# A change to a kernel

A Trainium2 kernel in raw Bass. Each change is traced through the code before it is run; then its result is given, and at the end why.

## The inputs

From the reference program:

~~~python
D_MODEL = 1024
BATCH = 1
SEQ = 512
DEPTH = 1
N_META = 16
ATT_HEADS = 4
ATT_HEAD_DIM = 64
ATT_V_DIM = 2 * ATT_HEAD_DIM
REC_HEADS = 4
REC_DK = 128
REC_DV = 128
ATT_WIDTH = ATT_HEADS * ATT_V_DIM
REC_WIDTH = REC_HEADS * REC_DV
MIX_WIDTH = ATT_WIDTH + REC_WIDTH
COL_SIZES = (
    ATT_HEADS * 2 * ATT_HEAD_DIM,
    ATT_HEADS * 2 * ATT_HEAD_DIM,
    ATT_WIDTH,
    REC_HEADS * REC_DK,
    REC_HEADS * REC_DK,
    REC_WIDTH,
    REC_WIDTH,
)
IN_COLS = sum(COL_SIZES)
SPLIT_POINTS = tuple(int(v) for v in np.cumsum(COL_SIZES)[:-1])
Q_BLOCK = 128
REC_CHUNK = 64
ROPE_THETA = 10000.0
PEER_HEADS = 8
PEER_QUERY_DIM = 256
N_KEYS = 128
N_EXPERTS = N_KEYS * N_KEYS
PEER_TOPK = 16
PEER_BLOCK = 128
EPS = 1e-6
DEPTH_2 = 4
N_MIXERS = 3
EXPAND = 2
D_INNER = EXPAND * D_MODEL
POOL_WINDOWS = (2, 4, 8, 16)
N_POOL_GROUPS = len(POOL_WINDOWS)
POOL_GROUP = D_INNER // N_POOL_GROUPS
CONV_WIDTH = 3
N_HEADS = 16
QK_NOPE_DIM = 128
QK_ROPE_DIM = 64
Q_LORA_RANK = 384
def setup_inputs(seed=0):
    out = dict(first_inputs(seed))
    for name, value in second_inputs(seed + 1).items():
        if name != "x":
            out[name + "_2"] = value
    return out
def setup_inputs(seed=0):
    import zlib
    import numpy as np
    out = dict(_drawn_inputs(seed))
    spreads = {}
    factors = {'diff_lambda_k2': 4.173,
     'pool_norm_2': 2.777,
     'pool_scale_2': 3.941,
     'conv_norm_2': 2.79,
     'mla_norm_2': 8.0,
     'mla_q_norm_2': 8.0,
     'mla_kv_norm_2': 8.0,
     'final_norm_2': 2.795}
    for name, (base, spread) in spreads.items():
        noise = np.random.default_rng([zlib.crc32(name.encode()), seed]).standard_normal(out[name].shape)
        drawn = base * np.exp(spread * noise) if base else spread * noise
        out[name] = __import__('jax').numpy.asarray(drawn.astype(out[name].dtype))
    for name, factor in factors.items():
        out[name] = (out[name] * factor).astype(out[name].dtype)
    return out
~~~

## The kernel

This version passes the check below. Parts that the changes do not touch are left out, as marked.

~~~python
import math
from contextlib import ExitStack
import numpy as np
import concourse.bass as bass
from concourse import mybir
F32 = mybir.dt.float32
F32R = mybir.dt.float32r
I32 = mybir.dt.int32
U32 = mybir.dt.uint32
ALU = mybir.AluOpType
ACT = mybir.ActivationFunctionType
AX_X = mybir.AxisListType.X
P = 128
D = 1024
KD = D // P
T = 512
TT = T // P
M = 16
TM = T + M
# ... lines 20 to 29 left out
KI = DI // P
WINDOWS = (2, 4, 8, 16)
MLA_HEADS = 16
QL, KL = 3, 2
MLA_SCALE = (128 + 64) ** -0.5
COLUMNS = 53200
STAGE = 64
AHEAD = 11
PER_STAGE = 10
TAIL = KEYS - AHEAD * TT - PER_STAGE * 8
RING = 4
# ... lines 41 to 47 stand in the diff
    for name, n in parts:
        out[name] = at
        at += n
    return out, at
SLAB_AT, N_FIRST = _starts(_FIRST, 0)
# ... lines 53 to 56 left out
BY_VECTOR = ("pin0", "pgrp0", "pout0", "cin", "cout", "pin1", "pgrp1", "pout1")
# ... lines 58 to 65 left out
            counts[slab] = n[who]
            if who:
                vector.add(slab)
    return counts, vector
LOW_N, VECTOR_SLABS = _low_counts()
# ... lines 71 to 77 stand in the diff
    for name, n in _FIRST + _SECOND:
        s0, t0 = SLAB_AT[name], TILE_AT[name]
        for i in range(n):
            if name == "av":
                t = i if i < 3 else 4
# ... lines 83 to 86 left out
            elif name.startswith(("wo", "wq")) or name in ("ak", "aq", "rf", "rq", "rg", "cin", "mz", "mlat") or name.startswith("pin"):
                t = i
            elif name in ("cout", "mout") or name.startswith("pout"):
# ... lines 90 to 92 left out
            elif name == "mqr":
                t = (8 * i + 7) // 3
            elif name == "mhead":
# ... lines 96 to 104 left out
NORMS = (("mix", 8), ("att", HEADS), ("rec", HEADS), ("ffn", 8), ("fin1", 8), ("pool0", 8), ("conv", 8), ("mla", 8), ("qlat", 3), ("kvlat", 2), ("pool1", 8), ("fin2", 8))
NORM_I = {name: i for i, (name, _) in enumerate(NORMS)}
NORM_K = dict(NORMS)
NORM_AT, _ = _starts(NORMS, 0)
STREAMED = ("ffn", "fin1", "conv", "mla", "pool1", "fin2")
SPLIT_AT, _ = _starts([(name, n) for name, n in NORMS if name in ("mix", "ffn", "pool0", "conv", "mla", "qlat", "kvlat", "pool1")], 0)
# ... lines 111 to 122 left out
class Steps:
# ... lines 124 to 129 left out
    def wait(self, n=None):
        self.eng.wait_ge(self.sem, at(self.n if n is None else n, self.i, self.per))
# ... lines 132 to 137 left out
def build(nc, a):
    with ExitStack() as ctx:
        psA = ctx.enter_context(nc.psum_tensor("ring_banks", [P, 4, 512], F32))
        psB = ctx.enter_context(nc.psum_tensor("work_banks", [P, 4, 512], F32))
# ... lines 142 to 157 left out
        hT = region("hT", KD, T)
        xn = region("xn", KD, T)
# ... lines 160 to 165 left out
        sq = region("sq", 2, TM)
        ms = region("ms", TM)
        rt = region("rt", TM)
# ... lines 169 to 177 left out
        def pcol(name, i=0, n=1):
            c = PAR_AT[name] + i
            return par[:, c:c + n]
# ... lines 181 to 280 left out
        mz = region("mz", KI, T)
        mz_lo = rounded("mz_lo", "mz", KI, T)
        lat = region("lat", QL + KL + 1, T)
        lat_hi = rounded("lat_hi", "lat", QL + KL, T)
        latn = region("latn", QL + KL, T)
# ... lines 286 to 311 left out
        xsc = sem("normed_scaled")
        xhi = sem("normed_hi_ready")
# ... lines 314 to 322 left out
        out_ = sem("tile_taken")
        sqr = sem("square_ready")
        squ = sem("square_summed")
        tot = sem("streamed_squares_summed")
        msr = sem("mean_square_ready")
        rtr = sem("root_ready")
        xnr = sem("normed_ready")
# ... lines 330 to 398 left out
        s_out = sem("output_written")
# ... lines 400 to 413 left out
        def _(sp):
            def load_slab(src, s, j, i=None):
                if s >= RING:
                    step = 0 if i is None else FREED[s] - FREED[s - RING]
                    sp.wait_ge(done, at(FREED[s - RING], i, step))
                piece = src[j] if i is None else src[bass.ds(i * RING + j, 1)].rearrange("o p n -> p (o n)")
                sp.dma_start(slot[s % RING], piece.rearrange("p (k m) -> p k m", k=8)).then_inc(loaded[s % RING], 16)
# ... lines 421 to 440 left out
            sp.dma_start(hT, a["xT"]).then_inc(s_in, 16)
            sp.dma_start(hM, a["metaT"]).then_inc(s_in, 16)
            sp.dma_start(const, a["const"]).then_inc(s_in, 16)
            sp.dma_start(par, a["par"]).then_inc(s_in, 16)
            layer("ak", 4)
            sp.dma_start(cosA, a["cosA"]).then_inc(s_tab, 16)
            sp.dma_start(sinA, a["sinA"]).then_inc(s_tab, 16)
            for name, n in _FIRST[1:]:
                layer(name, n)
                if name == "rf":
                    sp.wait_ge(xm_l, 1)
                    sp.dma_start(reset, a["reset"]).then_inc(s_tab3, 16)
                if name == "rq":
                    sp.wait_ge(s_rope, 2 * HEADS)
                    sp.dma_start(lgm, a["levels"]).then_inc(s_tab3, 16)
            for s in range(U_AT, U_AT + RING):
                load_slab(a["u"], s, s - U_AT)
            def next_u(u, i=None):
                s = U_AT + RING + u
                if u < KEYS - RING:
                    sp.wait_ge(done, at(FREED[s - RING], i, 4))
                    piece = a["u"][s - U_AT] if i is None else a["u"][bass.ds(i * 4 + (s - U_AT), 1)].rearrange("o p n -> (o p) n")
                    sp.dma_start(slot[s % RING], piece.rearrange("p (k m) -> p k m", k=8)).then_inc(loaded[s % RING], 16)
                sp.wait_ge(out_, at(TILE_AT["hid"] + u + 1, i, 4))
                dst = a["early"][u] if i is None else a["early"][bass.ds(i * 4 + u, 1)].rearrange("o p t -> (o p) t")
                sp.dma_start(dst, early[u % 4]).then_inc(p_hw[u % 4], 16)
# ... lines 467 to 469 left out
            for t in range(T // STAGE):
                for r in range(PER_STAGE):
                    next_u(AHEAD * TT + PER_STAGE * t + r)
                if t == 0:
                    sp.wait_ge(p_tc, TT)
                    sp.dma_start(vbuf[0], a["v"][0].rearrange("p (j d) -> p j d", j=4)).then_inc(p_v[0], 16)
                sp.wait_ge(p_st, STAGE // 4 * (t + 1))
# ... lines 477 to 479 left out
            def group(g, b, gi):
                vsrc = a["v"][g] if gi is None else a["v"][bass.ds(gi * 2 + g, 1)].rearrange("o p n -> (o p) n")
                gsrc = a["gates"][g] if gi is None else a["gates"][bass.ds(gi * 2 + g, 1)].rearrange("o i t n -> (o i) t n")
                if gi is not None:
                    sp.wait_ge(p_y, gi * 2 + (g - 1))
                sp.dma_start(gbuf[:, b].rearrange("p t r n -> p t (r n)"), gsrc).then_inc(p_g[b], 16)
                esrc = a["early"][4 * g:4 * g + 4] if gi is None else a["early"][bass.ds(gi * 8 + 4 * g, 4)]
                sp.dma_start(ge[:, b], esrc.rearrange("r p t -> p r t")).then_inc(p_hl[b], 16)
                if g:
                    sp.dma_start(vbuf[b], vsrc.rearrange("p (j d) -> p j d", j=4)).then_inc(p_v[b], 16)
            for b in range(2):
                sp.wait_ge(p_gw[b], T // STAGE // 2 * 2 * 16)
# ... lines 492 to 495 left out
            for b in range(4):
                sp.wait_ge(p_hw[b], KEYS // 4 * 16)
            with sp.Fori(0, 15) as i:
# ... lines 499 to 502 left out
            sp.wait_ge(xnr, NORM_AT["pool0"])
            sp.dma_start(rcnt, a["counts"]).then_inc(s_tab2, 16)
            for name, n in _SECOND:
                layer(name, n, first=name != "pin0")
                if name == "cout":
                    sp.wait_ge(done, TILE_AT["cout"] + 8)
                    sp.dma_start(posi.bitcast(I32), a["positions"]).then_inc(s_tab2, 16)
# ... lines 510 to 518 stand in the diff
            pool.wait_ge(s_ones, 1)
            def split_slab(s, i=None):
                pool.wait_ge(whr, at(slab_n(s), i, RING))
                w_hi, w_lo = slab(s)
                pool.tensor_tensor(w_lo, slot[s % RING], w_hi.bitcast(F32), ALU.subtract).then_inc(split, 1)
            def split_slabs(s0, n):
                with pool.Fori(0, n // RING) as i:
                    for r in range(RING):
                        split_slab(s0 + r, i)
                for s in range(s0 + n // RING * RING, s0 + n):
                    split_slab(s)
# ... lines 530 to 534 left out
            split_slabs(0, SLAB_AT["ri"])
            pool.wait_ge(s_rope, 2 * HEADS)
            pool.memset(pairT, 0.0).then_inc(g_z, 1)
            split_slabs(SLAB_AT["ri"], SLAB_AT["wo"] - SLAB_AT["ri"])
            pool.wait_ge(g_x, 1)
            pool.tensor_tensor(kd, kd, kk, ALU.mult).then_inc(g_q, 1)
            pool.wait_ge(g_x, 3)
            pool.tensor_tensor(qd, qd, q_rec, ALU.mult).then_inc(g_q, 1)
            split_slabs(SLAB_AT["wo"], SLAB_AT["sk"] - SLAB_AT["wo"])
            split_slabs(U_AT, KEYS)
# ... lines 545 to 551 stand in the diff
                n, k0, kn = NORM_I[name], NORM_AT[name], NORM_K[name]
                if n:
                    pe.wait_ge(msr, n)
                if name in STREAMED:
                    pe.wait_ge(squ, k0 + kn)
                    pe.matmul(psB[:, 3, :], ones, newt[:, 0:T], start=True, stop=True).then_inc(tot, 1)
                    return
                for k in range(kn):
                    pe.wait_ge(sqr, k0 + k + 1)
                    if meta:
                        pe.matmul(psB[:, 2, 0:M], ones, sq[:, (k0 + k) % 2, T:TM], start=(k == 0), stop=(k == kn - 1))
                    pe.matmul(psB[:, 3, :], ones, sq[:, (k0 + k) % 2, 0:T],
                              start=(k == 0), stop=(k == kn - 1)).then_inc(squ, 1)
            def norm_heads(name, keys=False):
                pe.wait_ge(msr, NORM_I[name])
                for h in range(HEADS):
                    k = NORM_AT[name] + h
                    if keys and h == HEADS - 1:
                        pe.wait_ge(g_k, HEADS)
                    pe.wait_ge(sqr, k + 1)
                    pe.matmul(psB[:, h, :], ones, sq[:, k % 2, 0:T], start=True, stop=True).then_inc(squ, 1)
            def free_bank(t, i=None, per=0):
                if t >= RING:
                    pe.wait_ge(out_, at(t - RING + 1, i, per))
                return psA[:, t % RING, :]
            def project8(name, n, x=(xh, xlo), meta=False, between=None, fresh=None):
                s0, t0 = SLAB_AT[name], TILE_AT[name]
                def tiles(r0, count, i, first=0):
                    for r in range(r0, r0 + count):
                        slab_in(pe, s0 + first + r, i)
                        free_bank(t0 + first + r, i, 4)
                    for k in range(8):
                        if fresh and count == 2:
                            pe.wait_ge(fresh[0], fresh[1] + k + 1)
                        for r in range(r0, r0 + count):
                            w = pick(slab(s0 + r), k)
                            if meta and k == 7:
                                pe.wait_ge(xm_l, 1)
                                for km in range(8):
                                    product(pe, psB[:, r, 0:M], pick(slab(s0 + r), km), pick((xmh, xmlo), km), km == 0, km == 7)
# ... lines 592 to 604 stand in the diff
                            tiles(r, 1, i, first)
            def project16(name, x, ready, base=0):
                s0, t0 = SLAB_AT[name], TILE_AT[name]
                with pe.Fori(0, 2) as i:
                    for r in range(4):
                        bank = free_bank(t0 + r, i, 4)
                        for half in range(2):
                            if r == 0:
                                pe.wait_ge(ready, base + 8 * half + 8)
# ... lines 614 to 618 left out
            def tokens_first(name, meta_bank, between):
                s0, t0 = SLAB_AT[name], TILE_AT[name]
                for r in range(4):
                    between(r)
# ... lines 623 to 638 left out
            def rotate(j):
                pe.wait_ge(out_, j + 1)
# ... lines 641 to 644 left out
            def rotate_some(r):
                if r == 1:
                    pe.wait_ge(out_, TILE_AT["rf"] + 4)
# ... lines 648 to 656 left out
            pe.wait_ge(out_, TILE_AT["av"] + TT + 1)
            def filler(name, r):
                s0, t = SLAB_AT[name], TILE_AT[name] + r
                pe.wait_ge(out_, t)
# ... lines 661 to 750 left out
            pe.wait_ge(msr, NORM_I["att"] + 1)
# ... lines 752 to 759 left out
            pe.wait_ge(out_, TILE_AT["rg"] + 4)
# ... lines 761 to 792 left out
            pe.wait_ge(out_, TILE_AT["wq"] + 16)
# ... lines 794 to 855 left out
            pe.wait_ge(out_, TILE_AT["hid"] + KEYS)
            spread(0, None, first=True)
            spread(1, None)
            with pe.Fori(0, 14) as i:
# ... lines 860 to 863 left out
            pe.wait_ge(p_ya, KD)
            norm("fin1")
            def pool_layer(j):
                norm(f"pool{j}")
                project8(f"pin{j}", 32, fresh=(xnr, NORM_AT[f"pool{j}"]))
# ... lines 869 to 871 left out
                with pe.Fori(0, 2) as i:
                    for r in range(4):
                        slab_in(pe, s0 + r, i)
                        for half in range(2):
                            t = 2 * r + half
                            bank = free_bank(t0 + t, i, 8)
                            for k in range(4):
                                x = tuple(v[:, bass.ds(i * 8 + (t // 4 * 4 + k), 1), :].rearrange("p o n -> p (o n)")
                                          for v in (pooledh, pooled))
                                mm = product(pe, bank, pick(slab(s0 + r), 4 * half + k), x, k == 0, k == 3)
                            mm.then_inc(done, 1)
                project16(f"pout{j}", (xx, zb_lo), z_h, 16 * j)
            pool_layer(0)
            norm("conv")
# ... lines 886 to 901 stand in the diff
            s0, t0 = SLAB_AT["mqr"], TILE_AT["mqr"]
            def rotate_queries(t):
                pe.wait_ge(out_, t0 + t + 1)
                pe.wait_ge(s_rope, 2 * HEADS + max(t, 1))
                pe.matmul(psB[:, (t + 1) % 2, :], rot, qrope[:, t, :], start=True, stop=True).then_inc(s_perm, 1)
            for t in range(8):
                bank = free_bank(t0 + t)
                for k in range(QL):
# ... lines 910 to 912 left out
                    mm = product(pe, bank, pick(slab(s0 + w // 8), w % 8), pick((lat_hi, lat_lo), k), k == 0, k == QL - 1)
# ... lines 914 to 917 left out
            def head_tile(x, h, i):
                s = SLAB_AT["mhead"] + h
                t = TILE_AT["mhead"] + (x if h == 0 else 4 * h - 1 + x)
                w, ln = slab(s), (lat_hi, lat_lo)
                bank = free_bank(t, i, 16)
                if x == 0:
                    slab_in(pe, s, i)
                    for k in range(QL):
                        mm = product(pe, bank, pick(w, k), pick(ln, k), k == 0, k == QL - 1)
                elif x == 1:
                    for k in range(KL):
# ... lines 929 to 935 left out
            def mla_scores(c, i):
                h, n = divmod(c, TT)
                e, keys = h % 2, (n + 1) * P
                if n == 0:
                    pe.wait_ge(out_, at(TILE_AT["mhead"] + (2 if h == 0 else 4 * h + 1), i, 16))
# ... lines 941 to 955 left out
            def mla_weigh(c, i):
# ... lines 957 to 960 left out
                if n == 0:
                    free_bank(t, i, 16)
                    pe.wait_ge(out_, at(TILE_AT["mhead"] + (3 if h == 0 else 4 * h + 2), i, 16))
# ... lines 964 to 993 left out
        def _(act):
            def slab_high(s, i=None, per=RING):
                act.wait_ge(loaded[s % RING], at(16 * (s // RING + 1), i, 16 * per // RING))
                act.activation(whi[s % RING], slot[s % RING], ACT.Copy).then_inc(whr, 1)
            def norm(name, src, meta=None, ready=None, during=(), behind=()):
                n, k0, kn = NORM_I[name], NORM_AT[name], NORM_K[name]
                for k in range(kn):
                    if k0 + k >= 2:
                        act.wait_ge(squ, k0 + k - 1)
                    if ready:
                        act.wait_ge(ready[0], ready[1] + k + 1)
                    if meta:
                        act.activation(sq[:, (k0 + k) % 2, T:TM], meta(k), ACT.Square)
                    act.activation(sq[:, (k0 + k) % 2, 0:T], src(k), ACT.Square).then_inc(sqr, 1)
                    for s in during[k] if during else ():
                        slab_high(s)
                act.wait_ge(msr, n + 1)
                w = TM if meta else T
                act.activation(rt[:, 0:w], ms[:, 0:w], ACT.Abs_reciprocal_sqrt).then_inc(rtr, 1)
                for k in range(kn if name in SPLIT_AT else 0):
                    act.wait_ge(xsc, SPLIT_AT[name] + k + 1)
                    full, rounded_ = ((latn[:, k, :], lat_hi[:, k, :]) if name == "qlat" else
                                  (latn[:, QL + k, :], lat_hi[:, QL + k, :]) if name == "kvlat" else
                                  (xn[:, k, :], xh[:, k, :]))
                    act.activation(rounded_, full, ACT.Copy).then_inc(xhi, 1)
                if meta:
                    act.wait_ge(xm_s, 1)
                    act.activation(xmh, xm[:, 0:KD, :], ACT.Copy).then_inc(xm_h, 1)
                for s in behind:
                    slab_high(s)
            def squares(name, first, heads=range(HEADS)):
                for h in heads:
                    k = NORM_AT[name] + h
                    act.wait_ge(squ, k - 1)
                    act.activation(sq[:, k % 2, 0:T], mixed[:, first + h, :], ACT.Square).then_inc(sqr, 1)
            def root(name):
                act.wait_ge(msr, NORM_I[name] + 1)
                act.activation(head_root, head_ms, ACT.Abs_reciprocal_sqrt).then_inc(rtr, 1)
            def take(dst, t, i=None, per=0, func=ACT.Copy, rows=P, bank=None):
                act.wait_ge(done, at(t + 1, i, per))
                act.activation(dst, psA[0:rows, t % RING if bank is None else bank, :], func).then_inc(out_, 1)
# ... lines 1035 to 1058 left out
            for t in range(TT):
                act.activation(av[:, t, :], psA[:, (TILE_AT["av"] + t) % RING, :], ACT.Copy).then_inc(out_, 1)
            act.activation(av[0:M, TT, :], psB[0:M, 3, :], ACT.Copy).then_inc(out_, 1)
# ... lines 1062 to 1080 left out
            for n in range(HEADS * TT):
# ... lines 1082 to 1088 left out
                act.activation(wT[0:M, TT, :], meta_turned(i), ACT.Copy).then_inc(a_c, 1)
# ... lines 1090 to 1095 left out
                if i == TT - 1:
                    act.wait_ge(a_o, n + 1)
                    act.activation(mixed[:, h, :], psA[:, 3, :], ACT.Copy).then_inc(a_oc, 1)
# ... lines 1099 to 1107 left out
                if n == 3:
                    act.wait_ge(out_, TILE_AT["rq"] + 4)
                    act.activation(q_rec, q_rec, ACT.Silu).then_inc(g_qs, 1)
# ... lines 1111 to 1117 left out
            def take_keys(h):
                act.wait_ge(g_t, h + 1)
                act.activation(kdT[:, h, 0:TT, :], psA[:, 1 + h % 2, :].rearrange("p (a b) -> p a b", b=P), ACT.Copy)
                act.activation(kdT[0:M, h, TT, :], meta_keys(h), ACT.Copy).then_inc(g_k, 1)
# ... lines 1122 to 1131 left out
            act.wait_ge(out_, TILE_AT["rg"] + 4)
            act.activation(gate, gate, ACT.Silu).then_inc(g_gs, 1)
            for h in range(HEADS):
                act.wait_ge(g_o, h + 1)
                act.activation(mixed[:, HEADS + h, :], psA[:, h, :], ACT.Copy).then_inc(g_oc, 1)
# ... lines 1137 to 1140 left out
            norm("ffn", lambda k: hT[:, k, :], ready=(out_, TILE_AT["wo"]),
                 during=[(wo + 4 + k,) for k in range(6)] + [(), ()], behind=(wq + 2, wq + 3))
# ... lines 1143 to 1183 left out
            def stages(t0, i):
                for t in (t0, t0 + 1):
                    if t >= 2:
                        act.wait_ge(p_gw[t % 2], at(32 * (t // 2), i, 32))
                    for c in range(STAGE // 4):
                        q = c % 4
                        act.wait_ge(p_om, at(STAGE // 4 * t + c + 1, i, STAGE // 2))
                        act.activation(stage[t % 2].rearrange("p g r t -> p (g r) t")[:, :, 4 * c:4 * c + 4]
                                       .rearrange("p j t -> p t j"),
                                       psB[:, q, :].rearrange("p (t j) -> p t j", j=P), ACT.Copy).then_inc(p_st, 1)
# ... lines 1194 to 1198 left out
            def split_v_hi(b, gi):
                act.wait_ge(p_v[b], at(16, gi, 16))
                for r in range(4):
                    act.activation(vhi[b][:, r, :], vbuf[b][:, r, :], ACT.Copy).then_inc(p_vh, 1)
# ... lines 1203 to 1205 left out
            with act.Fori(0, 16) as i:
                for b in range(2):
                    split_v_hi(b, i)
            for r in range(RING):
                slab_high(SLAB_AT["pin0"] + r)
            norm("fin1", lambda k: hT[:, k, :], ready=(p_ya, 0))
            def pairs(s0):
                return [(s0 + 2 * k + 4, s0 + 2 * k + 5) for k in range(7)] + [()]
            def pool_layer(j):
                s0 = SLAB_AT[f"pin{j}"]
                norm(f"pool{j}", lambda k: hT[:, k, :], ready=(out_, TILE_AT["mout"]) if j else (xnr, NORM_AT["fin1"]),
                     during=pairs(s0 - 16) if j else (), behind=(s0 + 2, s0 + 3) if j else ())
                t0 = TILE_AT[f"pin{j}"]
                act.wait_ge(u_a, j + 1)
                def turn(m0, i):
                    for c in range(2):
                        if m0 or i is not None:
                            act.wait_ge(u_p, at(16 * j + m0 + c - 1, i, 2))
                        take(upad[:, c, M:TM], t0 + 2 * (m0 + c), i, 4)
                        slab_high(s0 + 2 * (m0 + c) + 4, i)
                        m = m0 + c if i is None else None
                        z = zb[:, m, :] if i is None else zb[:, bass.ds(i * 2 + m0 + c, 1), :].rearrange("p o n -> p (o n)")
                        take(z, t0 + 2 * (m0 + c) + 1, i, 4, func=ACT.Silu)
                        slab_high(s0 + 2 * (m0 + c) + 5, i)
                turn(0, None)
                with act.Fori(0, 7) as i:
                    turn(2, i)
# ... lines 1233 to 1239 stand in the diff
                if m:
                    act.wait_ge(c_y, at(m, i, 1))
                for x in range(4):
                    take(cbuf[:, x, :], TILE_AT["cin"] + 4 * m + x, i, 4, func=ACT.Silu if x == 3 else ACT.Copy)
                    slab_high(cin + 4 * m + x + 4, i)
# ... lines 1245 to 1269 stand in the diff
                    slab_high(head0 + t // 2 - 1)
            slab_high(head0 + 3)
            act.wait_ge(s_rope, 2 * HEADS + 9)
            def take_head(x, h, i):
                t = TILE_AT["mhead"] + (x if h == 0 else 4 * h - 1 + x)
                e = h % 2
                if x == 0:
                    rows = slice(64 * e, 64 * e + 64)
                    pair = (qrope[rows, h // 2, :] if i is None else
                            qrope[rows, bass.ds(i * 2 + h // 2, 1), :].rearrange("p o n -> p (o n)"))
                    act.activation(qrh[rows, e, :], pair, ACT.Copy)
                take((qh[:, e, :], kh[:, e, :], vh[:, e].rearrange("p a b -> p (a b)"))[x], t, i, 16)
# ... lines 1282 to 1288 left out
            def mla_head(h, i):
                for n in range(TT):
# ... lines 1291 to 1296 left out
                    act.activation(mpT[:, c % 2, 0:n + 1, :],
                                   psB[:, 2 + c % 2, 0:(n + 1) * P].rearrange("p (a b) -> p a b", b=P), ACT.Copy).then_inc(m_c, 1)
# ... lines 1299 to 1319 left out
            norm("fin2", lambda k: hT[:, k, :], ready=(out_, TILE_AT["pout1"]),
                 during=pairs(SLAB_AT["pout1"])[:6] + [(), ()])
        @block.vector
        def _(dve):
# ... lines 1324 to 1328 left out
            def norm(name, src, dst, g, meta=False, width=D, during=(), behind=()):
                n, k0, kn = NORM_I[name], NORM_AT[name], NORM_K[name]
                if name in STREAMED:
                    dve.wait_ge(tot, STREAMED.index(name) + 1)
                else:
                    dve.wait_ge(squ, k0 + kn)
                w = T
                if meta:
                    w = TM
                    dve.tensor_scalar(ms[:, T:TM], psB[:, 2, 0:M], 1.0 / width, EPS, ALU.mult, ALU.add)
                dve.tensor_scalar(ms[:, 0:T], psB[:, 3, :], 1.0 / width, EPS, ALU.mult, ALU.add).then_inc(msr, 1)
                for s in during:
                    slab_low(s)
                dve.wait_ge(rtr, n + 1)
                if n:
                    dve.wait_ge(xnr, k0)
                step(dve.scalar_tensor_tensor(newt[:, 0:w], rt[:, 0:w], -0.5, rt[:, 0:w], ALU.mult, ALU.mult))
                step.wait()
                step(dve.tensor_tensor(newt[:, 0:w], newt[:, 0:w], ms[:, 0:w], ALU.mult))
                step.wait()
                step(dve.scalar_tensor_tensor(rstd[:, 0:w], newt[:, 0:w], 1.5, rt[:, 0:w], ALU.add, ALU.mult))
                step.wait()
                wide = name in SPLIT_AT
                def lo(k):
                    dve.wait_ge(xhi, SPLIT_AT[name] + k + 1)
                    full, low, high = (v[:, k, :] if name == "qlat" else v[:, QL + k, :] if name == "kvlat" else v[:, k, :]
                                       for v in ((latn, lat_lo, lat_hi) if name.endswith("lat") else (xn, xlo, xh)))
                    dve.tensor_tensor(low, full, high.bitcast(F32), ALU.subtract).then_inc(xnr, 1)
                for k in range(kn):
                    dve.scalar_tensor_tensor(dst(k), src(k), g(k), rstd[:, 0:T], ALU.mult, ALU.mult).then_inc(xsc if wide else xnr, 1)
                    if wide and k:
                        lo(k - 1)
                if wide:
                    lo(kn - 1)
                if meta:
                    for k in range(kn):
                        ins = dve.scalar_tensor_tensor(xm[:, k, :], hM[:, k, :], g(k), rstd[:, T:TM], ALU.mult, ALU.mult)
                    ins.then_inc(xm_s, 1)
                    dve.wait_ge(xm_h, 1)
                    dve.wait_ge(xm_s, 1)
                    dve.tensor_tensor(xmlo, xm[:, 0:KD, :], xmh.bitcast(F32), ALU.subtract).then_inc(xm_l, 1)
                for s in behind:
                    slab_low(s)
            def norm_heads(name, first, g):
                mean, root, r = head_ms, head_root, head_rstd
                k0 = NORM_AT[name]
                dve.wait_ge(squ, k0 + HEADS)
                dve.tensor_scalar(mean, psBf, 1.0 / P, EPS, ALU.mult, ALU.add).then_inc(msr, 1)
                dve.wait_ge(rtr, NORM_I[name] + 1)
# ... lines 1378 to 1383 left out
                for h in range(HEADS):
                    m = mixed[:, first + h, :]
                    dve.scalar_tensor_tensor(m, m, g(h), r[:, h * T:(h + 1) * T], ALU.mult, ALU.mult).then_inc(xnr, 1)
            def norm_stream(name, dst=None, during=(), behind=()):
                norm(name, lambda k: hT[:, k, :], dst or (lambda k: xn[:, k, 0:T]), lambda k: pcol(name, k),
                     during=during, behind=behind)
            def add_square(name, k):
                x = NORM_AT[name] + k
                dve.wait_ge(sqr, x + 1)
                dve.wait_ge(squ, x)
                total, square = newt[:, 0:T], sq[:, x % 2, 0:T]
                ins = dve.tensor_tensor(total, total, square, ALU.add) if k else dve.tensor_copy(total, square)
                ins.then_inc(squ, 1)
            def add_tiles(name, then, upto=0):
                s0, t0 = SLAB_AT[name], TILE_AT[name]
                for k in range(KD):
                    dve.wait_ge(done, t0 + k + 1)
                    dve.tensor_tensor(hT[:, k, :], hT[:, k, :], psA[:, (t0 + k) % RING, :], ALU.add).then_inc(out_, 1)
                    if k:
                        add_square(then, k - 1)
                    for s in range(s0 + 2 * k + 3, min(s0 + 2 * k + 5, upto)):
                        slab_low(s)
                add_square(then, KD - 1)
# ... lines 1407 to 1412 left out
            dve.tensor_tensor(lb[:, 3, :], pcol("lb1", 0, 4), pcol("lb0", 0, 4), ALU.subtract).then_inc(s_lam, 1)
# ... lines 1414 to 1422 left out
            dve.wait_ge(out_, TILE_AT["rf"] + 4)
# ... lines 1424 to 1545 left out
            for h in range(HEADS):
                dve.wait_ge(xnr, NORM_AT["att"] + h + 1)
# ... lines 1548 to 1550 left out
            for h in range(HEADS):
                dve.wait_ge(xnr, NORM_AT["rec"] + h + 1)
# ... lines 1553 to 1556 left out
            dve.wait_ge(out_, TILE_AT["wo"] + 8)
# ... lines 1558 to 1561 left out
            def best16(rows):
                first, cut, second = [], [], []
                for row, rest, best, where in rows:
                    first.append(step(dve.max(best[:, 0:8], row)))
                for x, (row, rest, best, where) in enumerate(rows):
                    step.wait(first[x])
# ... lines 1568 to 1576 left out
            for tt in range(TT):
                dve.wait_ge(out_, TILE_AT["sk"] + 4 * tt + 4)
# ... lines 1579 to 1652 left out
            for d in range(KD):
                dve.wait_ge(p_yd, d + 1)
                bank = psA[:, d, :] if d < 4 else psB[:, d - 4, :]
                dve.tensor_tensor(hT[:, d, :], hT[:, d, :], bank, ALU.add).then_inc(p_ya, 1)
# ... lines 1657 to 1660 left out
            def pool_layer(j):
# ... lines 1662 to 1668 left out
                for g in range(len(WINDOWS)):
                    with dve.Fori(0, 2) as i:
                        step.enter(i, 2 * (g + 4))
                        for c in range(2):
                            m = 4 * g + c
                            slab_low(s0 + 2 * m + 3, i)
                            dve.wait_ge(out_, at(t0 + 2 * m + 1, i, 4))
# ... lines 1676 to 1695 left out
                dve.wait_ge(out_, t0)
                s0 = SLAB_AT[name]
                with dve.Fori(0, 2) as i:
                    step.enter(i, 8)
                    for r in range(8):
                        dve.wait_ge(done, at(t0 + r + 1, i, 8))
                        z = zb[:, bass.ds(i * 8 + r, 1), :].rearrange("p o n -> p (o n)")
                        dve.scalar_tensor_tensor(z, psA[:, (t0 + r) % RING, :],
                                                 par[:, bass.ds(i * 8 + (PAR_AT[f"pscale{j}"] + r), 1)], z,
                                                 ALU.mult, ALU.mult).then_inc(out_, 1)
                        dve.wait_ge(out_, at(t0 + r + 1, i, 8))
# ... lines 1707 to 1715 left out
                add_tiles(f"pout{j}", "fin2" if j else "conv", s0 + 16 + 2 * (j == 0))
                dve.wait_ge(out_, TILE_AT[f"pout{j}"] + 8)
            dve.wait_ge(xnr, NORM_AT["fin1"] + KD)
            pool_layer(0)
            step(dve.memset(chpad[:, 0:2], 0.0))
            cin = SLAB_AT["cin"]
            norm_stream("conv", behind=(cin + 2,))
            def conv_w(k, m, i):
                c = PAR_AT["convw"] + 16 * k + m
                return par[:, c:c + 1] if i is None else par[:, bass.ds(i + c, 1)]
            with dve.Fori(0, 16) as i:
                step.enter(i, 7)
                t0 = TILE_AT["cin"]
                c, h, b, z = (cbuf[:, x, :] for x in range(4))
                dve.wait_ge(out_, at(t0 + 2, i, 4))
                step(dve.tensor_tensor(chpad[:, 2:T + 2], c, h, ALU.mult))
                step.wait()
                slab_low(cin + 3, i)
# ... lines 1734 to 1739 left out
                slab_low(cin + 4, i)
                dve.wait_ge(out_, at(t0 + 3, i, 4))
                step(dve.tensor_tensor(cacc[:, 1, :], cacc[:, 0, :], b, ALU.mult))
                step.wait()
                slab_low(cin + 5, i)
                dve.wait_ge(out_, at(t0 + 4, i, 4))
                step(dve.tensor_tensor(cacc[:, 0, :], cacc[:, 1, :], z, ALU.mult))
                step.wait()
                low, high = (v[:, bass.ds(i, 1), :].rearrange("p o n -> p (o n)") for v in (yb, yh))
                step(dve.tensor_copy(high, cacc[:, 0, :]))
                step.wait()
                dve.tensor_tensor(low, cacc[:, 0, :], high.bitcast(F32), ALU.subtract).then_inc(c_y, 1)
# ... lines 1752 to 1760 stand in the diff
            freq = const[:, CONST_AT["invfreq"]:CONST_AT["invfreq"] + 1]
            step(dve.tensor_scalar(ang, ang, freq, None, ALU.mult))
            step.wait()
            turn = 2.0 * math.pi
            c1 = 6.28125
            c2 = float(np.float32(np.round((turn - c1) * 2.0 ** 20) / 2.0 ** 20))
            c3 = turn - c1 - c2
            magic = 1.5 * 2.0 ** 23
            for dst, quarter in ((sin2, 0.0), (cos2, 0.25)):
# ... lines 1770 to 1776 left out
                for c in (c1, c2, c3):
                    step(dve.scalar_tensor_tensor(dst, rn, -c, src, ALU.mult, ALU.add))
                    step.wait()
                    src = dst
# ... lines 1781 to 1788 stand in the diff
            step.wait()
            for t in range(-1, 8):
                dve.wait_ge(s_perm, 2 * HEADS + t + 2)
                dve.wait_ge(s_rope, 2 * HEADS + t + 1)
                raw = lat[:, QL + KL, :] if t < 0 else qrope[:, t, :]
# ... lines 1794 to 1805 left out
            def mla_gate(h, i):
                t = TILE_AT["mhead"] + (63 if h == MLA_HEADS - 1 else 4 * h + 6)
                dve.wait_ge(out_, at(t + 1, i, 16))
                z, low, high = ((v[:, h, 0:T] if i is None else v[:, bass.ds(i * 4 + h, 1), 0:T].rearrange("p o n -> p (o n)"))
                                for v in (mz, mz_lo, xx))
# ... lines 1811 to 1840 left out
            add_tiles("mout", "pool1")
            dve.wait_ge(out_, TILE_AT["mout"] + 8)
            pool_layer(1)
            norm_stream("fin2")
def _tiles(w):
    k, n = w.shape
    return w.reshape(k // P, P, n // P, P).transpose(2, 1, 0, 3)
def _slabs(tiles):
    n, _, k, _ = tiles.shape
    flat = tiles.transpose(0, 2, 1, 3).reshape(n * k, P, P)
    return flat.reshape(n * k // 8, 8, P, P).transpose(0, 2, 1, 3).reshape(-1, P, SLAB)
# ... lines 1852 to 1878 left out
def _layout(x):
    f = np.ascontiguousarray
# ... lines 1881 to 1886 left out
    w1 = np.concatenate([rows[n] if n in rows else _slabs(_tiles(part[n])) for n in ("ak", "aq", "rf", "av", "rq", "ri", "rg")] +
                        [_slabs(_tiles(x["w_out"][0])), _slabs(_tiles(x["peer_w_query"][0])), sub])
    u = x["peer_u"][0].reshape(P, KEYS, KD, P).transpose(1, 3, 2, 0).reshape(KEYS, P, SLAB)
    v = x["peer_v"][0].reshape(P, KEYS // 4, 4, D).transpose(1, 0, 2, 3).reshape(KEYS // 4, P, 4 * D)
    def pool(j):
        w = _tiles(x["pool_w_in_2"][j])
        w = np.stack([w[0:KI], w[KI:]], axis=1).reshape(2 * KI, P, KD, P)
        grp = np.concatenate([_tiles(g) for g in x["pool_w_grp_2"][j]])
        return [_slabs(w), _slabs(grp), _slabs(_tiles(x["pool_w_out_2"][j]))]
    c = _tiles(x["conv_w_in_2"][0]).reshape(4, KI, P, KD, P)
    conv = [_slabs(np.stack([c[1], c[2], c[0], c[3]], axis=1).reshape(4 * KI, P, KD, P)),
            _slabs(_tiles(x["conv_w_out_2"][0]))]
    w = x["mla_w_in_2"][0]
    kr = w[:, 640:704]
    qup = x["mla_w_q_up_2"][0].reshape(QL * P, MLA_HEADS, 192)
    kvup = x["mla_w_kv_up_2"][0].reshape(KL * P, MLA_HEADS, 256)
    heads = []
    for h in range(MLA_HEADS):
# ... lines 1905 to 1911 stand in the diff
    par = [_columns(x[n].reshape(-1)) for n in ("mix_norm_w", "ffn_norm_w", "final_norm_w")]
    par += [_columns(x["pool_norm_2"][0]), _columns(x["pool_norm_2"][1])]
    par += [_columns(x[n].reshape(-1)) for n in ("conv_norm_2", "mla_norm_2", "final_norm_2", "mla_q_norm_2", "mla_kv_norm_2")]
    par += [_columns(x["pool_scale_2"][0]), _columns(x["pool_scale_2"][1]), _columns(x["conv_w_2"].reshape(-1)),
            _columns(x["rec_lb_logits"][0]), _columns(x["rec_lb_logits"][1]), _columns(x["rec_norm_w"].reshape(-1)),
            _columns(x["diff_subln_w"].reshape(-1))]
    lam = np.concatenate([x[n].reshape(-1) for n in ("diff_lambda_q1", "diff_lambda_k1", "diff_lambda_q2", "diff_lambda_k2")])
    par.append(np.broadcast_to(lam, (P, 256)))
    return dict(
        xT=f(x["x"][0].reshape(T, KD, P).transpose(2, 1, 0)), metaT=f(x["meta_tokens"].reshape(M, KD, P).transpose(2, 1, 0)),
        w1=f(w1), w2=f(w2), u=f(u), v=f(v), par=f(np.concatenate(par, axis=1)),
        positions=f(np.broadcast_to(x["positions_2"].astype(np.int32), (P, T))), **_constants())
def kernel(**inputs):
    import concourse.bacc as bacc
    from concourse.bass_utils import run_bass_kernel_spmd
    arrays = _layout({k: np.asarray(v) for k, v in inputs.items()})
# ... lines 1928 to 1931 left out
    a["out"] = nc.dram_tensor("out", (P, KD, T), F32, kind="ExternalOutput").ap()
    build(nc, a)
    r = run_bass_kernel_spmd(nc, [arrays], core_ids=[0])
    return np.asarray(r.results[0]["out"]).transpose(2, 1, 0).reshape(1, T, D)
~~~

## The check

Each version is built for the chip and then run in the instruction-level simulator with its race detector on. The run must end, and the outputs must be finite and agree with the reference within bounds. A version can fail by a data race, a semaphore race, a deadlock, NaN or inf, wrong values, a read of memory that it has not written, or a refusal by the build. The simulator fills memory that was never written with NaN and refuses most reads of bytes that still belong to an earlier tile.

## Change 1, to the kernel above

~~~diff
--- before.py
+++ after.py
@@ -41,7 +41,7 @@
 SLAB = 8 * P
 _FIRST = (("ak", 4), ("aq", 4), ("rf", 4), ("av", 4), ("rq", 4), ("ri", 4), ("rg", 4), ("wo", 8), ("wq", 16), ("sk", 2))
 _SECOND = (("pin0", 32), ("pgrp0", 8), ("pout0", 16), ("cin", 64), ("cout", 16),
-           ("mz", 16), ("mlat", 6), ("mqr", 3), ("mhead", 16), ("mout", 16),
+           ("mlat", 6), ("mz", 16), ("mqr", 3), ("mhead", 16), ("mout", 16),
            ("pin1", 32), ("pgrp1", 8), ("pout1", 16))
 def _starts(parts, at):
     out = {}
@@ -71,7 +71,7 @@
 TILE_AT, N_TILES = _starts(
     (("ak", 4), ("aq", 4), ("rf", 4), ("av", 5), ("rq", 4), ("ri", 5), ("rg", 4), ("wo", 8), ("wq", 16), ("sk", 16),
      ("hid", KEYS), ("pin0", 32), ("pgrp0", 16), ("pout0", 8), ("cin", 64), ("cout", 8),
-     ("mz", 16), ("mlat", 6), ("mqr", 8), ("mhead", 64), ("mout", 8),
+     ("mlat", 6), ("mz", 16), ("mqr", 8), ("mhead", 64), ("mout", 8),
      ("pin1", 32), ("pgrp1", 16), ("pout1", 8)), 0)
 def _freed():
     need = {}
@@ -510,9 +510,10 @@
                 if name == "mout":
                     sp.wait_ge(done, TILE_AT["mout"] + 8)
                     sp.dma_start(rcnt, a["counts"]).then_inc(s_tab2, 16)
-            sp.wait_ge(xnr, NORM_AT["fin2"] + KD)
-            sp.dma_start(a["out"], xn[:, :, 0:T]).then_inc(s_out, 16)
-            sp.wait_ge(s_out, 16)
+            for k in range(KD):
+                sp.wait_ge(xnr, NORM_AT["fin2"] + k + 1)
+                sp.dma_start(a["out"][:, k, :], xn[:, k, :]).then_inc(s_out, 16)
+            sp.wait_ge(s_out, 16 * KD)
         @block.gpsimd
         def _(pool):
             pool.memset(ones, 1.0).then_inc(s_ones, 1)
@@ -545,7 +546,7 @@
             with pool.Fori(0, 16) as i:
                 for b in range(2):
                     split_v(b, i)
-            split_slabs(SLAB_AT["mz"], SLAB_AT["pin1"] - SLAB_AT["mz"])
+            split_slabs(SLAB_AT["mlat"], SLAB_AT["pin1"] - SLAB_AT["mlat"])
         @block.tensor
         def _(pe):
             def norm(name, meta=False):
@@ -592,13 +593,13 @@
                             mm = product(pe, psA[:, (t0 + r) % RING, :], w, pick(x, k, slice(0, T)), k == 0, k == 7)
                             if k == 7:
                                 mm.then_inc(done, 1)
-                    if between:
+                    if between and i is None:
                         between(r0)
                 if fresh:
                     tiles(0, 2, None)
-                for r in range(2 if fresh else 0, 4 if fresh or n == 4 else 0):
+                for r in range(2 if fresh else 0, 4 if fresh or between or n == 4 else 0):
                     tiles(r, 1, None)
-                first = 4 if fresh else 0
+                first = 4 if fresh or between else 0
                 if n - first >= 4 and (fresh or n > 4):
                     with pe.Fori(0, (n - first) // 4) as i:
                         for r in range(4):
@@ -886,16 +887,20 @@
             project8("cin", 64, fresh=(xnr, NORM_AT["conv"]))
             project16("cout", (yh, yb), c_y)
             norm("mla")
-            project8("mz", 16, fresh=(xnr, NORM_AT["mla"]))
-            for r in range(6):
+            project8("mlat", 4, fresh=(xnr, NORM_AT["mla"]))
+            for r in range(4, 6):
                 s, t = SLAB_AT["mlat"] + r, TILE_AT["mlat"] + r
                 slab_in(pe, s)
                 bank = free_bank(t)
                 for k in range(8):
                     mm = product(pe, bank, pick(slab(s), k), pick((xh, xlo), k, slice(0, T)), k == 0, k == 7)
                 mm.then_inc(done, 1)
-            norm("qlat")
-            norm("kvlat")
+                if r == 4:
+                    norm("qlat")
+            def norm_keys(r):
+                if r == 0:
+                    norm("kvlat")
+            project8("mz", 16, between=norm_keys)
             pe.wait_ge(out_, TILE_AT["mlat"] + 6)
             pe.matmul(psB[:, 0, :], rot, lat[:, QL + KL, :], start=True, stop=True).then_inc(s_perm, 1)
             pe.wait_ge(xnr, NORM_AT["kvlat"] + KL)
@@ -1233,7 +1238,7 @@
                 for r in range(RING, 8 + RING):
                     slab_high(SLAB_AT[f"pgrp{j}"] + r)
             pool_layer(0)
-            cin, mz0 = SLAB_AT["cin"], SLAB_AT["mz"]
+            cin, mz0, lat0 = SLAB_AT["cin"], SLAB_AT["mz"], SLAB_AT["mlat"]
             norm("conv", lambda k: hT[:, k, :], ready=(out_, TILE_AT["pout0"]), during=pairs(cin - 16),
                  behind=(cin + 2, cin + 3))
             def conv_turn(m, i):
@@ -1245,25 +1250,50 @@
             conv_turn(0, None)
             with act.Fori(0, 15) as i:
                 conv_turn(1, i)
-            norm("mla", lambda k: hT[:, k, :], ready=(out_, TILE_AT["cout"]), during=pairs(mz0 - 16),
-                 behind=(mz0 + 2, mz0 + 3))
-            with act.Fori(0, 4) as i:
+            norm("mla", lambda k: hT[:, k, :], ready=(out_, TILE_AT["cout"]), during=pairs(lat0 - 16),
+                 behind=(lat0 + 2, lat0 + 3))
+            def take_lat(r):
+                take(lat[:, r, :], TILE_AT["mlat"] + r)
+                slab_high(lat0 + 4 + r)
+            def take_mz(r):
+                take(mz[:, r, :], TILE_AT["mz"] + r, func=ACT.Silu)
+                slab_high(mz0 + 4 + r)
+            def lat_squares(name, first):
+                act.wait_ge(out_, TILE_AT["mlat"] + first + NORM_K[name])
+                for k in range(NORM_K[name]):
+                    x = NORM_AT[name] + k
+                    act.wait_ge(squ, x - 1)
+                    act.activation(sq[:, x % 2, 0:T], lat[:, first + k, :], ACT.Square).then_inc(sqr, 1)
+            def lat_root(name):
+                act.wait_ge(msr, NORM_I[name] + 1)
+                act.activation(rt[:, 0:T], ms[:, 0:T], ACT.Abs_reciprocal_sqrt).then_inc(rtr, 1)
+            def lat_highs(name, first):
+                for k in range(NORM_K[name]):
+                    act.wait_ge(xsc, SPLIT_AT[name] + k + 1)
+                    act.activation(lat_hi[:, first + k, :], latn[:, first + k, :], ACT.Copy).then_inc(xhi, 1)
+            for r in range(QL):
+                take_lat(r)
+            lat_squares("qlat", 0)
+            for r in range(QL, 6):
+                take_lat(r)
+            lat_root("qlat")
+            lat_squares("kvlat", QL)
+            lat_highs("qlat", 0)
+            take_mz(0)
+            take_mz(1)
+            lat_root("kvlat")
+            lat_highs("kvlat", QL)
+            take_mz(2)
+            take_mz(3)
+            with act.Fori(0, 3) as i:
                 for r in range(4):
-                    take(mz[:, bass.ds(i * 4 + r, 1), :].rearrange("p o n -> p (o n)"), TILE_AT["mz"] + r, i, 4, func=ACT.Silu)
-                    slab_high(mz0 + 4 + r, i)
-            for r in range(6):
-                take(lat[:, r, :], TILE_AT["mlat"] + r)
-                if r < 5:
-                    slab_high(SLAB_AT["mlat"] + 4 + r)
-            act.wait_ge(out_, TILE_AT["mlat"] + 6)
-            norm("qlat", lambda k: lat[:, k, :])
-            norm("kvlat", lambda k: lat[:, QL + k, :])
+                    take(mz[:, bass.ds(i * 4 + (4 + r), 1), :].rearrange("p o n -> p (o n)"), TILE_AT["mz"] + 4 + r, i, 4, func=ACT.Silu)
+                    slab_high(mz0 + 8 + r, i)
             act.wait_ge(m_ang, 1)
             act.activation(sin2, sin2, ACT.Sin).then_inc(m_tab, 1)
             act.wait_ge(m_ang, 2)
             act.activation(cos2, cos2, ACT.Sin).then_inc(m_tab, 1)
             head0 = SLAB_AT["mhead"]
-            slab_high(head0)
             for t in range(8):
                 take(qrope[:, t, :], TILE_AT["mqr"] + t)
                 if t in (4, 6):
@@ -1752,9 +1782,11 @@
                 dve.wait_ge(c_y, i + 1)
                 slab_low(cin + 6, i)
                 step.leave(16)
-            add_tiles("cout", "mla", SLAB_AT["mz"])
+            add_tiles("cout", "mla", SLAB_AT["mlat"])
             dve.wait_ge(out_, TILE_AT["cout"] + 8)
             norm_stream("mla")
+            norm("qlat", lambda k: lat[:, k, :], lambda k: latn[:, k, :], lambda k: pcol("qlat", k), width=QL * P)
+            norm("kvlat", lambda k: lat[:, QL + k, :], lambda k: latn[:, QL + k, :], lambda k: pcol("kvlat", k), width=KL * P)
             dve.wait_ge(s_tab2, 32)
             step(dve.tensor_copy(ang, posi.bitcast(I32)))
             step.wait()
@@ -1781,8 +1813,6 @@
                 step(dve.tensor_scalar(dst, dst, quarter * turn, None, ALU.add))
                 step.wait()
                 dve.tensor_scalar(dst, dst, 3.1415925, -3.1415925, ALU.min, ALU.max).then_inc(m_ang, 1)
-            norm("qlat", lambda k: lat[:, k, :], lambda k: latn[:, k, :], lambda k: pcol("qlat", k), width=QL * P)
-            norm("kvlat", lambda k: lat[:, QL + k, :], lambda k: latn[:, QL + k, :], lambda k: pcol("kvlat", k), width=KL * P)
             dve.wait_ge(m_tab, 2)
             sign = const[:, CONST_AT["sign"]:CONST_AT["sign"] + 1]
             step(dve.tensor_scalar(sin2, sin2, sign, None, ALU.mult))
@@ -1905,7 +1935,7 @@
         t = np.concatenate([qup[:, h, 0:P].reshape(QL, P, P), kvup[:, h, 0:P].reshape(KL, P, P),
                             kvup[:, h, P:].reshape(KL, P, P), np.zeros((1, P, P), np.float32)])
         heads.append(t.transpose(1, 0, 2).reshape(P, SLAB))
-    mla = [_slabs(_tiles(w[:, 704:])), _slabs(_tiles(np.concatenate([w[:, 0:640], kr, kr], axis=1))),
+    mla = [_slabs(_tiles(np.concatenate([w[:, 0:640], kr, kr], axis=1))), _slabs(_tiles(w[:, 704:])),
            _slabs(_tiles(qup[:, :, P:].reshape(QL * P, MLA_HEADS * 64))), np.stack(heads),
            _slabs(_tiles(x["mla_w_out_2"][0]))]
     w2 = np.concatenate(pool(0) + conv + mla + pool(1))
~~~

### Trace

1. Hunks in order.
 - `_SECOND` and `TILE_AT`: `mlat` (6) moves before `mz` (16), which shifts slab and tile indices inside that range.
 - sp: eight output DMAs on `s_out`, one per k of `xn`, with a final wait for 128.
 - pool: `split_slabs` starts at `mlat`.
 - pe `project8`: `between` runs only where `i is None`; with `between`, four tiles are peeled and `first` is 4.
 - pe MLA: `mlat` four tiles plus two, `norm("qlat")` after tile 4, `norm("kvlat")` after `mz` tile 0. Uses `psB[:,3]`, `squ`, `sqr`, `msr`.
 - act: new helpers over `lat`, `sq`, `rt`, `lat_hi`, `mz`; a three-trip loop; `slab_high(head0)` removed.
 - dve: `add_tiles` bound renamed; the two latent norms move ahead of the angle tables.
 - `_layout`: weight order swapped.

2. Order tables. Old offsets were mz 0..15, mlat 16..21; new ones are mlat 0..5, mz 6..21, in slabs and in tiles alike. Both names take `t = i` in `_freed`, so the list `FREED` by slab number has the same values. `mqr` starts at offset 22 in both orders. `_layout` puts the 640+kr+kr columns (6 tiles) first and `w[:, 704:]` (16 tiles) second, matching `_SECOND`. The body of `layer` is left out; it is already called with 6 slabs for `mlat` and 16 for `mz`.

3. Low halves. Neither name is in `BY_VECTOR`, so the pool engine makes them: 6+16+3+16+16 = 57 slabs, the same count from the same slab number. `add_tiles("cout", "mla", SLAB_AT["mlat"])` has the old numeric bound.

4. Does ACT produce high halves in slab order, as `slab_n` requires? `pairs(lat0 - 16)` ends at lat0+1 and `behind` gives lat0+2, lat0+3. `take_lat` 0..5 gives lat0+4..9, which is mz0+3 at the end. `take_mz` 0..3 gives mz0+4..7. The loop gives mz0+8..19: mz0+16..18 are `mqr`, and mz0+19 is `head0`. So the removed `slab_high(head0)` is covered by trip 2, r=3. Then head0+1, +2, +3 follow. No slab is skipped or doubled.

5. Can a `slab_high` overwrite `whi` still in use? Each waits for `loaded`, whose DMA waits for `done` at `FREED[s - RING]`. For lat0+9 that is lat0+5, tile 5; the PE reaches tile 5 needing only `out_` at mlat+2 and the high half from `take_lat(1)`.

6. `project8("mz", 16, between=norm_keys)`: `range(0, 4)` runs r=0..3 peeled, `first = 4`, then `Fori(0, 3)`. Slabs and banks use index mod 4, and `first` is 4, so `slab(s0 + r)` and `(t0 + r) % RING` agree. In the last trip (i=2, r=3) `slab_in` and `free_bank` count to tile 15. ACT's loop uses `mz` index i*4+4+r, also 4..15. For an n=4 caller with `between`, the old code also ran four peeled tiles and no loop. Some other callers of `project8` are left out.

7. Squares. NORM_AT: mla 48, qlat 56, kvlat 59. ACT writes x=56 after `squ` >= 55, 57 after 56, 58 after 57. The last needs the first qlat matmul, which sits after PE tile 4. Tile 4 needs slab lat0+4, given by `take_lat(0)`, and `out_` at mlat+1. Both precede the squares on ACT, so there is no cycle. kvlat: x=59 waits `squ` 58, x=60 waits 59; both come from the qlat group alone.

8. Could PE's `squ` increments mix with the DVE's mla ones? PE waits for `xnr` up to 56 in `tiles(0, 2)`, and those increments follow `add_square` on the DVE, so `squ` is already 56. Ordered.

9. PE `norm("qlat")` writes `psB[:,3]` after `msr` >= 8, the mla read. `norm("kvlat")` waits `msr` >= 9, the DVE's qlat read of that bank. The DVE reads after `squ` 59 and 61. No bank conflict arises there.

10. Chain of waits. DVE qlat: `squ` 59, `msr` 9, then `rtr` 9 from `lat_root("qlat")`. ACT next does the kvlat squares, then `lat_highs`, answering `xsc` 41..43 with `xhi`; the DVE's `lo(0)` comes after two scales and waits only for `xhi` 41. ACT `take_mz(0)` needs `done` for mz tile 0, which precedes `norm_keys`. `take_mz(1)` needs PE past kvlat: `msr` 9 and `sqr` 61 are already given. `lat_root("kvlat")` waits `msr` 10, which follows `squ` 61. Every wait has an earlier supplier.

11. `ms` and `rt` reuse: the DVE rewrites `ms` for kvlat after `rtr` 9; ACT rewrites `rt` after `msr` 10, which follows the DVE's `step.wait()` on its last read of `rt`. ACT reads `lat` for squares after its own `out_` wait.

12. Does `lat_hi` share bytes with `lat`, as `rounded("lat_hi", "lat", ...)` may suggest? If so, slice k is written only after `xsc` k+1, which the DVE posts on finishing its read of `lat[k]`, and the squares are earlier. Slice `QL + KL` lies outside `lat_hi` and stays for `rot`.

13. Lifetimes. `latn`, `lat_hi` and the low halves are now written while PE still reads `xh` and `xlo` for `mz`, and before the angle scratch is used. Formerly they came after all of those. The body of `region` and several placements are left out; printed lines show separate region names and no overlap among them, so nothing here establishes a clash.

14. Tables. The angle code moves behind the norms; it waits on `s_tab2` 32 as before. ACT waits `m_ang` after the `mz` loop, and of ACT the DVE's progress to that point needs nothing later than `lat_highs`, which ACT has passed. On the PE `s_perm` and the wait on `xnr` at kvlat+KL follow in that order, and ACT raises `m_tab` for the DVE. PE's mqr tiles wait for `free_bank`, whose `out_` values come from the mz takes.

15. Output. `fin2` is not in `SPLIT_AT`, so each scale posts `xnr` directly; DMA k waits 69+k+1. The slices are disjoint. The Trainium skill's DMA page warns that intermediate counts of a semaphore shared by DMAs in flight prove nothing; here only the full 8*16 = 128 is awaited, which every DMA must complete.

16. Weighing: the traced order, counts and waits close. The riskiest access is the early write of `latn` and `lat_hi` beside the `mz` matmuls, whose placement rests in part on left-out lines; the riskiest ordering, PE's kvlat write to `psB[:,3]`, is closed by `pe.wait_ge(msr, n)`. The forecast is a pass.

Verdict before the run: it passes the check (chance of passing: 75 in 100).

### Result

The version passed the check. It also gave the right result on a Trainium2 chip.

## Why change 1 passed

A near version failed with a data race:

~~~text
PsumBankConflict: PSUM bank conflict (core 0): PE WRITE(work_banks) and the earlier DVE READ(work_banks) both use PSUM bank 7, partitions 0-31, and nothing orders them: the earlier instruction is DVE instruction #2829 and engine PE is only synchronized with DVE instructions through #2826.
[cut]
~~~

From that version to this one:

~~~diff
--- before.py
+++ after.py
@@ -594,5 +594,5 @@
                             if k == 7:
                                 mm.then_inc(done, 1)
-                    if between:
+                    if between and i is None:
                         between(r0)
                 if fresh:
@@ -1936,5 +1936,5 @@
                             kvup[:, h, P:].reshape(KL, P, P), np.zeros((1, P, P), np.float32)])
         heads.append(t.transpose(1, 0, 2).reshape(P, SLAB))
-    mla = [_slabs(_tiles(w[:, 704:])), _slabs(_tiles(np.concatenate([w[:, 0:640], kr, kr], axis=1))),
+    mla = [_slabs(_tiles(np.concatenate([w[:, 0:640], kr, kr], axis=1))), _slabs(_tiles(w[:, 704:])),
            _slabs(_tiles(qup[:, :, P:].reshape(QL * P, MLA_HEADS * 64))), np.stack(heads),
            _slabs(_tiles(x["mla_w_out_2"][0]))]
~~~

The easiest place to break is the new callback on `project8("mz", 16, between=norm_keys)`. `tiles` receives `r0` = 0 for the first peeled tile, and again with `r` = 0 in each of the three trips of `pe.Fori`. `norm_keys` tests only `r == 0`, so `if between and i is None:` alone keeps `norm("kvlat")` from being traced inside the loop.

With plain `if between:`, the group is issued in the loop as well. Its waits are already met: `pe.wait_ge(msr, n)` asks for 9, the qlat read, and the `sqr` waits ask for 60 and 61. The PE therefore rewrites `psB[:, 3, :]` while the DVE's kvlat `tensor_scalar` of that bank, which raises `msr` to 10, may still be reading. The message gives a PE write and an earlier DVE read of `work_banks`, bank 7, with the PE synchronized only through #2826 and the read being #2829; bank 7 is likely `psB` index 3 and the read likely the kvlat one.

The deciding rule is the PSUM skill page's: two engines on one bank and quadrant need ordering. In the passing version the kvlat group is issued once, behind `msr` 9.

The weight-order lines also differ, but they change values and order no bank access.

The trace in hindsight. Step 9 decided it, with step 6's account of the peeled tiles; the wait on `msr` 9 covers a kvlat group issued once. No step said that `norm_keys` would fire again at `r` = 0 in the loop without the guard, so the closest risk was passed over.

Step 5 is false in "needing only `out_` at mlat+2 and the high half": tile 5 also stands behind `norm("qlat")`, so `msr` 8 and `sqr` 57 to 59 are needed, as are the pool's low halves. ACT posts those squares before `take_lat(3)`, so no cycle follows.

Step 14 is false in "whose `out_` values come from the mz takes" for half of the `mqr` tiles: `free_bank` waits for `out_` at t - 3, so the mz takes free only the first four, and the last four wait for the first four `mqr` takes. ACT makes those after the `m_ang` waits, which the DVE meets without the `mqr` tiles, so no cycle follows here either.

Steps 12 and 13 left the placement of `lat_hi` and `latn` open, since it rests in part on left-out lines; the pass settles that no clash there was reported.

To carry over. When a per-tile callback is given to a helper that runs both peeled tiles and a hardware loop, check whether its index test matches again inside the loop, and whether the waits in the callback are then already met.
